# A change to a kernel

A Trainium2 kernel in Tile. Each change is traced through the code before it is run; then its result is given, and at the end why.

## The inputs

From the reference program:

~~~python
D_MODEL = 2048
BATCH = 1
SEQ = 256
DEPTH = 4
N_MIXERS = 3
EPS = 1e-6
A_GROUPS = ((128, 1), (512, 4), (2048, 16))
A_N_GROUPS = 3
A_HEADS_PER_GROUP = 8
A_HEAD_DIM = 128
A_WIDTH = A_HEADS_PER_GROUP * A_HEAD_DIM
A_QKV_COLS = 3 * A_N_GROUPS * A_WIDTH
A_IN_COLS = A_QKV_COLS + A_WIDTH
A_ROT_DIM = A_HEAD_DIM // 4
A_ROPE_THETA = 500000.0
A_BLOCK = 128
B_WIDTH = D_MODEL
B_CONV_WIDTH = 31
B_IN_COLS = 3 * B_WIDTH
C_QK_DIM = 256
C_HEADS = D_MODEL // C_QK_DIM
C_V_DIM = 2 * C_QK_DIM
C_QK_WIDTH = C_HEADS * C_QK_DIM
C_V_WIDTH = C_HEADS * C_V_DIM
C_IN_COLS = 2 * C_QK_WIDTH + 2 * C_V_WIDTH
C_CHUNK = 128
C_ROPE_THETA = 10000.0
N_A = (DEPTH + 2) // 3
N_B = (DEPTH + 1) // 3
N_C = DEPTH // 3
kernel_name = "hybrid_dilated_conv_retention_trunk"
_drawn_inputs = setup_inputs
def setup_inputs(seed: int = 0) -> dict:
    key = jax.random.key(seed)
    ks = jax.random.split(key, 16)
    f32 = jnp.float32
    def dense(k, shape, fan_in):
        return jax.random.normal(k, shape, f32) * (fan_in ** -0.5)
    x = jax.random.normal(ks[0], (BATCH, SEQ, D_MODEL), f32)
    offset = jax.random.randint(ks[1], (BATCH, 1), 0, 4096, dtype=jnp.int32)
    positions = (jnp.arange(SEQ, dtype=jnp.int32)[None, :] + offset).astype(jnp.int32)
    norm_w = 1.0 + 0.02 * jax.random.normal(ks[2], (DEPTH, D_MODEL), f32)
    final_norm_w = 1.0 + 0.02 * jax.random.normal(ks[3], (D_MODEL,), f32)
    a_w_in = dense(ks[4], (N_A, D_MODEL, A_IN_COLS), D_MODEL)
    a_w_out = dense(ks[5], (N_A, A_WIDTH, D_MODEL), A_WIDTH)
    b_w_in = dense(ks[6], (N_B, D_MODEL, B_IN_COLS), D_MODEL)
    b_conv_w = dense(ks[7], (N_B, B_CONV_WIDTH, B_WIDTH), B_CONV_WIDTH)
    b_conv_b = 0.01 * jax.random.normal(ks[8], (N_B, B_WIDTH), f32)
    b_ln_w = 1.0 + 0.02 * jax.random.normal(ks[9], (N_B, B_WIDTH), f32)
    b_ln_b = 0.01 * jax.random.normal(ks[10], (N_B, B_WIDTH), f32)
    b_w_out = dense(ks[11], (N_B, B_WIDTH, D_MODEL), B_WIDTH)
    c_w_in = dense(ks[12], (N_C, D_MODEL, C_IN_COLS), D_MODEL)
    c_w_out = dense(ks[13], (N_C, C_V_WIDTH, D_MODEL), C_V_WIDTH)
    return {"x": x, "positions": positions, "norm_w": norm_w, "final_norm_w": final_norm_w,
            "a_w_in": a_w_in, "a_w_out": a_w_out,
            "b_w_in": b_w_in, "b_conv_w": b_conv_w, "b_conv_b": b_conv_b,
            "b_ln_w": b_ln_w, "b_ln_b": b_ln_b, "b_w_out": b_w_out,
            "c_w_in": c_w_in, "c_w_out": c_w_out}
def setup_inputs(seed=0):
    import zlib
    import numpy as np
    out = dict(_drawn_inputs(seed))
    spreads = {}
    factors = {'final_norm_w': 2.944, 'b_conv_b': 5.45, 'b_ln_w': 5.218, 'b_ln_b': 8.0}
    for name, (base, spread) in spreads.items():
        noise = np.random.default_rng([zlib.crc32(name.encode()), seed]).standard_normal(out[name].shape)
        drawn = base * np.exp(spread * noise) if base else spread * noise
        out[name] = __import__('jax').numpy.asarray(drawn.astype(out[name].dtype))
    for name, factor in factors.items():
        out[name] = (out[name] * factor).astype(out[name].dtype)
    return out
~~~

## The kernel

This version passes the check below. Parts that the changes do not touch are left out, as marked.

~~~python
import math
from collections import deque
from contextlib import ExitStack
import numpy as np
import concourse.bass as bass
from concourse import mybir
from concourse._compat import with_exitstack
F32 = mybir.dt.float32
F32R = mybir.dt.float32r
I32 = mybir.dt.int32
AF = mybir.ActivationFunctionType
OP = mybir.AluOpType
PSUM = bass.MemoryType.PSUM
D = 2048
S = 256
KT = D // 128
EPS = 1e-6
NEG = -1e30
A_GCOLS = 3072
A_QKV = 9216
TAPS = 31
BUD = 4.7
BUD2 = 5.5
LOV = 46
PAD = TAPS - 1
NH_C = 8
TWO_PI = 2.0 * math.pi
PI_LO = 3.1415925
CW1 = 6.28125
CW2 = float(np.float32(math.floor((TWO_PI - CW1) * 2.0 ** 17) / 2.0 ** 17))
CW3 = float(np.float32(TWO_PI - CW1 - CW2))
MAGIC = 12582912.0
class Piece:
    def __init__(self, src, kk, n, mm, after=None, before=None, lo="v", budget=3.0):
        self.src, self.kk, self.n = src, kk, n
        self.mm, self.after, self.before, self.lo, self.budget = mm, after, before, lo, budget
        self.prep = None
@with_exitstack
def tile_hybrid_trunk(ctx: ExitStack, tc, x, positions, norm_w, final_norm_w, a_w_in, a_w_out,
                      b_w_in, b_conv_w, b_conv_b, b_ln_w, b_ln_b, b_w_out, c_w_in, c_w_out,
                      ident_d, mask_d, decay_d, freq_d, out):
    nc = tc.nc
    T, V, A, G = nc.tensor, nc.vector, nc.scalar, nc.gpsimd
    glob = ctx.enter_context(tc.tile_pool(name="glob", bufs=1))
    wpool = ctx.enter_context(tc.tile_pool(name="w", bufs=3))
    psum = ctx.enter_context(tc.tile_pool(name="psum", bufs=1, space=PSUM))
    ctx.enter_context(tc.manual_schedule())
    def ps_acc():
        return psum.tile([128, 512], F32, name="ps_acc", tag="acc", bufs=4)
    def ps_s():
        return psum.tile([128, 512], F32, name="ps_s", tag="s", bufs=2)
    def ps_t():
        return psum.tile([128, 512], F32, name="ps_t", tag="t", bufs=2)
    ident = glob.tile([128, 128], F32, name="ident")
    ones = glob.tile([128, 128], F32, name="ones")
    eps = glob.tile([128, 1], F32, name="eps")
    masks = glob.tile([128, 768], F32, name="masks")
    nw = glob.tile([128, KT, 4], F32, name="nw")
    bw = glob.tile([128, KT, 34], F32, name="bw")
    ropeA = glob.tile([32, 2, S], F32, name="ropeA")
    ropeC = glob.tile([128, 2, S], F32, name="ropeC")
    rstd = glob.tile([128, S], F32, name="rstd")
    rstd_p = glob.tile([128, S], F32, name="rstd_p")
    rcol = glob.tile([128, 2], F32, name="rcol")
    ssq = glob.tile([128, 2, S], F32, name="ssq")
    freq = glob.tile([128, 4], F32, name="freq")
    X = [glob.tile([128, 2, S], F32, name=f"x{i}") for i in range(8)]
    XHL = [glob.tile([128, 2, 2, S], F32R, name=f"xhl{i}") for i in range(8)]
    side, slow, rare = deque(), deque(), deque()
    scope = {}
    def open_scope(name, ntmp=5):
        def f():
            scope["ntmp"] = ntmp
            flush()
            if "stack" in scope:
                scope["stack"].close()
            st = ExitStack()
            scope["stack"] = st
            scope["pool"] = st.enter_context(tc.tile_pool(name=name, bufs=1, reuse_waits="tile"))
        return f
    def lt(shape, dt, tag, bufs=1):
        return scope["pool"].tile(shape, dt, name=tag, tag=tag, bufs=bufs)
    def tmp(shape):
        return lt(shape, F32, "tmp", scope["ntmp"])
    def push(cost, fn, brk=False, front=False):
        (side.appendleft if front else side.append)((cost, fn, brk))
    def pop(budget, avail):
        done = False
        while side and avail > 0 and (side[0][0] <= budget or not done):
            c, fn, brk = side.popleft()
            fn()
            done = True
            budget -= c
            avail -= 1
            if brk:
                break
    def flush():
        while side or slow or rare:
            for q in (slow, rare):
                if q:
                    q.popleft()()
            if side:
                side.popleft()[1]()
    def mm_ws(np_, p, kts, hold, xs, nb=1):
        def f(wh, wl):
            if p == 0:
                hold["ps"] = [ps_acc() for _ in range(nb)]
            last = p == np_ - 1
            kk = len(kts)
            order = [(nt, i) for nt in range(2 * nb) for i in range(kk)]
            if hold.get("kouter") and p == 0:
                order = [(nt, i) for i in range(kk) for nt in range(2 * nb)]
            for nt, i in order:
                xh, xl = xs(kts[i])
                ps = hold["ps"][nt // 2][:, (nt % 2) * S:(nt % 2 + 1) * S]
                w_h = wh[:, i, nt * 128:(nt + 1) * 128]
                w_l = wl[:, i, nt * 128:(nt + 1) * 128]
                st = p == 0 and nt % 2 == 0 and i == 0
                T.matmul(ps, w_h, xh, start=st, stop=False, skip_group_check=True)
                T.matmul(ps, w_h, xl, start=False, stop=False, skip_group_check=True)
                T.matmul(ps, w_l, xh, start=False, stop=last and i == kk - 1, skip_group_check=True)
        return f
    def mm_xs2(np_, p, kts, hold, xs):
        def f(wh, wl):
            if p == 0:
                hold["ps"] = [ps_acc()]
            kk = len(kts)
            for t in range(2):
                for i in range(kk):
                    ps = hold["ps"][0][:, t * 256:(t + 1) * 256]
                    xh, xl = (v[:, t * 128:(t + 1) * 128] for v in xs(kts[i]))
                    T.matmul(ps, xh, wh[:, i, :], start=p == 0 and t == 0 and i == 0, stop=False,
                             skip_group_check=True)
                    T.matmul(ps, xh, wl[:, i, :], start=False, stop=False, skip_group_check=True)
                    T.matmul(ps, xl, wh[:, i, :], start=False, stop=p == np_ - 1 and i == kk - 1,
                             skip_group_check=True)
        return f
    def mm_xs(np_, p, kts, hold, xs):
        def f(wh, wl):
            if p == 0:
                hold["ps"] = [ps_acc(), ps_acc()]
            kk = len(kts)
            order = [(i, t) for i in range(kk) for t in range(2)]
            if p == np_ - 1:
                order = [(i, t) for t in range(2) for i in range(kk)]
            for i, t in order:
                ps = hold["ps"][t]
                xh, xl = (v[:, t * 128:(t + 1) * 128] for v in xs(kts[i]))
                T.matmul(ps, xh, wh[:, i, :], start=p == 0 and i == 0, stop=False)
                T.matmul(ps, xh, wl[:, i, :], start=False, stop=False)
                T.matmul(ps, xl, wh[:, i, :], start=False, stop=p == np_ - 1 and i == kk - 1)
        return f
    def x_of(kt):
        return XHL[kt // 2][:, kt % 2, 0], XHL[kt // 2][:, kt % 2, 1]
    pieces = []
    def wslab(w, kt0, kk, c0, n):
        return w[kt0 * 128:(kt0 + kk) * 128, c0:c0 + n].rearrange("(k p) n -> p k n", p=128)
    def chunk_ws(w, c0, nk, after, xs=x_of, kt0=0, before=None, lo=lambda p: "v", budget=3.0, hold=None,
                 mm=None):
        hold = {} if hold is None else hold
        mm = mm or mm_ws
        np_ = nk // 8
        for p in range(np_):
            kts = list(range(p * 8, p * 8 + 8))
            pieces.append(Piece(wslab(w, kt0 + p * 8, 8, c0, 256), 8, 256, mm(np_, p, kts, hold, xs),
                                after=(lambda: after(hold["ps"][0])) if p == np_ - 1 else None,
                                before=before if p == 0 else None, lo=lo(p), budget=budget))
    def group_ws(w, c0, nk, after, xs, before=None, budget=3.0, lo=lambda p: "v"):
        holds = [{}, {}]
        np_ = nk // 4
        for p in range(np_):
            kts = list(range(p * 4, p * 4 + 4))
            for e in range(2):
                def done(e=e):
                    for b in range(2):
                        after(c0 // 256 + 2 * e + b, holds[e]["ps"][b])
                pieces.append(Piece(wslab(w, p * 4, 4, c0 + e * 512, 512), 4, 512,
                                    mm_ws(np_, p, kts, holds[e], xs, nb=2),
                                    after=done if p == np_ - 1 else None,
                                    before=before if p == 0 and e == 0 else None, lo=lo(p), budget=budget))
    def defer_first(n0, s1, s2, last=1):
        pieces[n0 + last].prep = s1
        def f(after=pieces[n0 + last].after):
            s2()
            after()
        pieces[n0 + last].after = None
        pieces[n0 + last + 1].prep = f
    def chunk_xs(w, c0, nk, after, xs=x_of, before=None, budget=3.0):
        hold = {}
        np_ = nk // 4
        for p in range(np_):
            kts = list(range(p * 4, p * 4 + 4))
            pieces.append(Piece(wslab(w, p * 4, 4, c0, 512), 4, 512, mm_xs(np_, p, kts, hold, xs),
                                after=(lambda: after(hold["ps"])) if p == np_ - 1 else None,
                                before=before if p == 0 else None, budget=budget))
    def row2(r):
        return r[:, None, :].to_broadcast([128, 2, S])
    def v3(ap):
        return ap.rearrange("p (n t) -> p n t", n=2)
    def norm_stats(perm_in, want_perm, want_col):
        def s1():
            ps = ps_t()
            for j in range(2):
                T.matmul(ps[:, 0:S], ones, ssq[:, j], start=j == 0, stop=j == 1)
            dst = rstd_p if perm_in else rstd
            A.activation(dst, ps[:, 0:S], AF.Sqrt, bias=eps)
            V.reciprocal(dst, dst)
            if want_perm and not perm_in:
                V.tensor_copy(rstd_p.rearrange("p (a b m) -> p a b m", a=4, b=4),
                              rstd.rearrange("p (m b a) -> p a b m", b=4, a=4))
        def s2():
            src = rstd_p if want_perm else rstd
            ps = ps_t()
            for t in range(2):
                T.transpose(ps[:, t * 128:(t + 1) * 128], src[:, t * 128:(t + 1) * 128], ident)
            V.tensor_copy(rcol, ps[:, 0:S].rearrange("p (t q) -> p t q", t=2)[:, :, 0])
        return s1, (s2 if want_col else None)
    def accum_ssq(c, sq):
        if c == 0:
            G.tensor_copy(ssq, sq)
        else:
            G.tensor_tensor(ssq, ssq, sq, op=OP.add)
    late = {}
    def new_x(c, ps, layer, perm):
        V.tensor_tensor(X[c], v3(ps), X[c], op=OP.add)
        if layer is None:
            return
        w = [nw[:, 2 * c + j, layer:layer + 1] for j in range(2)]
        hold = {}
        def hi():
            if perm:
                xw = hold["xw"] = tmp([128, 2, S])
                for j in range(2):
                    A.activation(xw[:, j].rearrange("p (a b m) -> p a b m", a=4, b=4),
                                 X[c][:, j].rearrange("p (m b a) -> p a b m", b=4, a=4), AF.Copy, scale=w[j])
                A.activation(XHL[c][:, :, 0], xw, AF.Copy)
            else:
                for j in range(2):
                    A.activation(XHL[c][:, j, 0], X[c][:, j], AF.Copy, scale=w[j])
            hold["sq"] = tmp([128, 2, S])
            A.activation(hold["sq"], X[c], AF.Square)
        def lo():
            if perm:
                V.tensor_tensor(XHL[c][:, :, 1], hold["xw"], XHL[c][:, :, 0].bitcast(F32), op=OP.subtract)
            else:
                for j in range(2):
                    V.scalar_tensor_tensor(XHL[c][:, j, 1], X[c][:, j], w[j], XHL[c][:, j, 0].bitcast(F32),
                                           op0=OP.mult, op1=OP.subtract)
            accum_ssq(c, hold["sq"])
        def both(prev):
            if prev:
                prev()
            hi()
        prev = late.pop("lo", None)
        if c < 7:
            late["lo"] = lo
            slow.append(lambda: both(prev))
        else:
            while slow:
                slow.popleft()()
            both(prev)
            lo()
    def rope_tables(dst, P, pos, f, sgn):
        a = tmp([128, S])[:P]
        n = tmp([128, S])[:P]
        V.tensor_scalar(a, pos, f, None, op0=OP.mult)
        V.tensor_scalar(n, a, 1.0 / TWO_PI, MAGIC, op0=OP.mult, op1=OP.add)
        V.tensor_scalar(n, n, MAGIC, None, op0=OP.subtract)
        for c in (CW1, CW2, CW3):
            V.scalar_tensor_tensor(a, n, -c, a, op0=OP.mult, op1=OP.add)
        V.tensor_scalar(a, a, PI_LO, -PI_LO, op0=OP.min, op1=OP.max)
        A.activation(n, a, AF.Sin, scale=0.5)
        A.activation(dst[:, 1], a, AF.Sin)
        V.tensor_tensor(n, n, n, op=OP.mult)
# ... lines 275 to 277 left out
    def load_pos(perm):
        pi = lt([128, S], I32, "tmp", scope["ntmp"])
        A.dma_start(pi, bass.AP(tensor=positions.tensor, offset=positions.offset, ap=[[0, 128], [1, S]]))
        pf = tmp([128, S])
        if perm:
            V.tensor_copy(pf.rearrange("p (a b m) -> p a b m", a=4, b=4),
                          pi.rearrange("p (m b a) -> p a b m", b=4, a=4))
        else:
            V.tensor_copy(pf, pi)
        return pf
    tc_open = []
    def layer_a(L, wi, wo, first, next_layer, final):
        st = {}
        VT, QK, ZT, OT = {}, {}, {}, {}
        def enter():
            open_scope("start" if first else f"a{L}", 7)()
            if first:
                start()
        def start():
# ... lines 297 to 302 left out
            for c4 in range(4):
                for t in range(2):
                    for a in range(2):
                        src = bass.AP(tensor=x.tensor, offset=x.offset + (2 * t + a) * D + c4 * 512,
                                      ap=[[4 * D, 4], [16 * D, 16], [1, 512]])
                        nc.sync.dma_start(xin[c4][a * 64:(a + 1) * 64, t, :], src)
                if c4 < 3:
                    load(c4)
# ... lines 311 to 316 left out
            B_ = {}
            def prep(c4):
# ... lines 319 to 325 left out
                for c in (2 * c4, 2 * c4 + 1):
# ... lines 327 to 330 left out
                    for j in range(2):
                        w = nw[:, 2 * c + j, L:L + 1]
                        V.scalar_tensor_tensor(XHL[c][:, j, 1], p3[:, j], w, XHL[c][:, j, 0].bitcast(F32),
                                               op0=OP.mult, op1=OP.subtract)
            def keep(c4):
                for c in (2 * c4, 2 * c4 + 1):
                    p3 = v3(B_[c])
                    sq = tmp([128, 2, S])
                    A.activation(sq, B_[c], AF.Square)
                    accum_ssq(c, sq)
                    for j in range(2):
                        V.tensor_copy(X[c][:, j].rearrange("p (m b a) -> p a b m", b=4, a=4),
                                      p3[:, j].rearrange("p (a b m) -> p a b m", a=4, b=4))
# ... lines 344 to 365 left out
        def params():
            pos, par = {}, []
            for h in range(2):
# ... lines 369 to 374 left out
                par.append(t)
            def turn(h):
                ps = ps_t()
                for i in range(8):
                    T.transpose(ps[:, i * 34:(i + 1) * 34], par[h][:, i * 128:(i + 1) * 128], ident[:34, :34])
                V.tensor_copy(bw[:, h * 8:(h + 1) * 8], ps[:, 0:272].rearrange("p (k c) -> p k c", c=34))
# ... lines 381 to 387 left out
        def after_v(g, half):
            def f(ps):
                v = lt([128, 2, 512], F32, "v", 7)
                VT[g, half] = v
                A.activation(v[:, 0], ps[0], AF.Copy, scale=rcol[:, 0:1])
                V.tensor_scalar(v[:, 1], ps[1], rcol[:, 1:2], None, op0=OP.mult)
            return f
        def after_qk(g, w, hp):
            def f(ps):
                q = lt([128, 2, S], F32, "qk", 8)
                QK[g, w, hp] = q
                V.tensor_tensor(q, v3(ps), row2(rstd_p), op=OP.mult)
                sw = tmp([128, 2, S])[:32]
                V.stream_shuffle(sw, q[:32], [(i + 16) % 32 for i in range(32)])
                G.tensor_tensor(q[:32], q[:32], ropeA[:, 0:1].to_broadcast([32, 2, S]), op=OP.mult)
                G.tensor_tensor(sw, sw, ropeA[:, 1:2].to_broadcast([32, 2, S]), op=OP.mult)
                G.tensor_tensor(q[:32], q[:32], sw, op=OP.add)
            return f
        def attention(hp):
            units = [(h, qt) for h in range(2) for qt in range(2)]
            U = {}
            scale = 128.0 ** -0.5
            def scores(u):
# ... lines 411 to 428 left out
                U[u] = p
            def turn(u):
                p = U[u]
                ps = ps_t()
                for b in range(4):
                    T.transpose(ps[:, b * 128:(b + 1) * 128], p[:, b * 128:(b + 1) * 128], ident)
                pt = tmp([128, 512])
                A.activation(pt, ps, AF.Copy)
                U[u] = pt
            def values(u):
# ... lines 439 to 447 left out
                blocks = [(0, 0, g0), (0, 1, g0 + 128), (1, qt, g1), (2, qt, g1 + 128)]
                for n, (g, kt, b) in enumerate(blocks):
                    T.matmul(ps, VT[g, hd // 4][:, kt, cs], pt[:, b:b + 128], start=n == 0, stop=n == 3)
                A.activation(o[:, h, qt * 128:(qt + 1) * 128], ps, AF.Copy)
            for n in range(7):
                def group(n=n):
                    if n >= 3:
                        values(units[n - 3])
                    if 2 <= n < 6:
                        turn(units[n - 2])
                    if n < 4:
                        scores(units[n])
                push(2.9, group, brk=True)
        def after_gate(hp):
            def f(ps):
                g = lt([128, 2, S], F32, "g", 3)
                V.tensor_tensor(g, v3(ps), row2(rstd_p), op=OP.mult)
                def z():
                    A.activation(g, g, AF.Silu)
                    zf = tmp([128, 2, S])
                    for h in range(2):
                        V.tensor_tensor(zf[:, h].rearrange("p (m b a) -> p a b m", b=4, a=4),
                                        OT[hp, "o"][:, h].rearrange("p (a b m) -> p a b m", a=4, b=4),
                                        g[:, h].rearrange("p (a b m) -> p a b m", a=4, b=4), op=OP.mult)
                    z_ = lt([128, 2, 2, S], F32R, "v", 7)
                    ZT[hp] = z_
                    A.activation(z_[:, :, 0], zf, AF.Copy)
                    V.tensor_tensor(z_[:, :, 1], zf, z_[:, :, 0].bitcast(F32), op=OP.subtract)
                push(1.5, z, front=hp < 3)
            return f
        s1, s2 = norm_stats(first, True, True)
        n0 = len(pieces)
        for i, (half, g) in enumerate((h, g) for h in range(2) for g in range(3)):
            chunk_xs(wi, g * A_GCOLS + 2048 + half * 512, KT, after_v(g, half), before=enter if i == 0 else None)
        defer_first(n0, s1, s2, 3)
        def qk(hp):
            for g in range(3):
                for w in range(2):
                    af = after_qk(g, w, hp)
                    if g == 2 and w == 1:
                        def af(ps, af=af):
                            af(ps)
                            attention(hp)
                    chunk_ws(wi, g * A_GCOLS + w * 1024 + hp * 256, KT, af)
        def gate(hp):
            chunk_ws(wi, A_QKV + hp * 256, KT, after_gate(hp), budget=4.6)
        for hp in range(4):
            qk(hp)
        for hp in range(4):
            gate(hp)
        def z_of(kt):
            return ZT[kt // 2][:, kt % 2, 0], ZT[kt // 2][:, kt % 2, 1]
        if not final:
            for c in range(8):
                chunk_ws(wo, c * 256, 8, lambda ps, c=c: new_x(c, ps, next_layer, False), xs=z_of,
                         before=flush if c == 0 else None, hold={"kouter": c == 0})
            return
        fin = {}
        def turn_x(c):
            def f():
                ps = ps_t()
                for j in range(2):
                    for t in range(2):
                        T.transpose(ps[:, (j * 2 + t) * 128:(j * 2 + t + 1) * 128],
                                    X[c][:, j, t * 128:(t + 1) * 128], ident)
                A.activation(X[c], ps, AF.Copy)
            return f
        def prep():
            for c in range(8):
                push(1.5, turn_x(c))
        pieces[n0].prep = prep
        def evict(c, t, ps):
            y = fin["y", c, t] = lt([128, 512], F32, "qk", 8)
            for e in range(2):
                V.tensor_tensor(y[:, e * 256:(e + 1) * 256].rearrange("p (j f) -> p j f", j=2),
                                ps[:, e * 256:(e + 1) * 256].rearrange("p (j f) -> p j f", j=2),
                                X[2 * c + e][:, :, t * 128:(t + 1) * 128], op=OP.add)
            A.activation(tmp([128, 512]), y, AF.Square, accum_out=fin["s"][:, t, c:c + 1])
            if c < 3:
                G.tensor_tensor(y, y, fin["fw", c // 2][:, c % 2], op=OP.mult)
        def finish(t):
            r = lt([128, 2], F32, "yr", 2)
            V.tensor_reduce(r[:, 0:1], fin["s"][:, t], mybir.AxisListType.X, OP.add)
            A.activation(r[:, 1:2], r[:, 0:1], AF.Sqrt, bias=eps, scale=1.0 / D)
            V.reciprocal(r[:, 1:2], r[:, 1:2])
            for c in (0, 2, 1, 3):
# ... lines 534 to 536 left out
                elif c == 0:
                    A.activation(y, y, AF.Copy, scale=r[:, 1:2])
                else:
                    V.tensor_scalar(y, y, r[:, 1:2], None, op0=OP.mult)
                nc.sync.dma_start(out[0, t * 128:(t + 1) * 128, c * 512:(c + 1) * 512], y)
        def after_out(c):
            def f(ps):
                for t in range(2):
                    evict(c, t, ps[t])
                    if c == 3:
                        finish(t)
            return f
        def enter_out():
            flush()
            fin["s"] = lt([128, 2, 4], F32, "ys")
            A.activation(lt([128, 1], F32, "warm"), eps, AF.Sqrt)
            for e in range(2):
                fw = fin["fw", e] = lt([128, 2, 512], F32, "v", 7)
                nc.sync.dma_start(fw, bass.AP(tensor=final_norm_w.tensor, offset=final_norm_w.offset + e * 1024,
                                              ap=[[0, 128], [1, 1024]]))
        for c in range(4):
            chunk_xs(wo, c * 512, 8, after_out(c), xs=z_of, before=enter_out if c == 0 else None)
    def layer_b(L, wi, wo, next_layer):
        CT, GT, ZT = {}, {}, {}
        ln = {}
        HEAD = 4
        def tok(ps, t):
            return ps[:, t * 256:(t + 1) * 256]
        def turn(src, dst):
            ps = ps_acc()
            for j in range(2):
                for t in range(2):
                    T.transpose(ps[:, j * S + t * 128:j * S + (t + 1) * 128], src[:, t, j * 128:(j + 1) * 128], ident)
            A.activation(dst, v3(ps), AF.Copy)
        def after_glu(c):
            def f(ps):
                sg = lt([128, 2, 256], F32, "sg", 2)
                for t in range(2):
                    A.activation(sg[:, t], tok(ps, t), AF.Sigmoid, scale=rcol[:, t:t + 1])
                ln["sg", c] = sg
            return f
        def after_val(c):
            def f(ps):
                sg = ln.pop(("sg", c))
                def m_():
                    for t in range(2):
                        V.scalar_tensor_tensor(sg[:, t], tok(ps, t), rcol[:, t:t + 1], sg[:, t],
                                               op0=OP.mult, op1=OP.mult)
                def t_():
                    u = lt([128, 2, PAD + S], F32, "u", 4)
                    G.memset(u[:, :, 0:PAD], 0.0)
                    turn(sg, u[:, :, PAD:])
                    conv(c, u)
                if c == 0:
                    m_()
                else:
                    slow.append(m_)
                slow.append(t_)
            return f
        def conv(c, u):
            ct = lt([128, 2, S], F32, "big", 19)
            CT[c] = ct
            st = {}
            def taps(k):
                def f():
                    if k == 0:
                        st["ps"] = [(ps_t if c % 2 else ps_s)() for _ in range(2)]
                    acc = [b[:, 0:S] for b in st["ps"]]
                    for j in range(2):
                        w = bw[:, 2 * c + j, k:k + 1]
                        src = u[:, j, k:k + S]
                        if k == 0:
                            A.activation(acc[j], src, AF.Identity, bias=bw[:, 2 * c + j, 31:32], scale=w)
                        else:
                            V.scalar_tensor_tensor(ct[:, j] if k == TAPS - 1 else acc[j], src, w, acc[j],
                                                   op0=OP.mult, op1=OP.add)
                return f
            for k in range(TAPS):
                push(0.78 if k else 0.1, taps(k))
                if k == 16 and c > 0:
                    push(0.0, lambda: rare.append(lambda: moments(c - 1)))
            if c == 7:
                layernorm()
        def add_to(key, src):
            if key in ln:
                G.tensor_tensor(ln[key], ln[key], src, op=OP.add)
            else:
                ln[key] = lt([128, 2, S], F32, key)
                G.tensor_copy(ln[key], src)
        D = {}
        def sq1(c, eng=None):
            D[c] = tmp([128, 2, S])
            (eng or G).tensor_tensor(D[c], CT[c], row2(ln["shift"]), op=OP.subtract)
        def sq2(c):
            A.activation(D[c], D[c], AF.Square)
        def sq3(c):
            add_to("lsq", D.pop(c))
        def moments(c):
            add_to("lsum", CT[c])
            if c == HEAD - 1:
                def mean():
                    ps = ln["ps"] = ps_acc()
                    for j in range(2):
                        T.matmul(ps[:, 0:S], ones, ln["lsum"][:, j], start=j == 0, stop=j == 1)
                def keep():
                    ln["shift"] = lt([128, S], F32, "shift")
                    A.activation(ln["shift"], ln["ps"][:, 0:S], AF.Copy, scale=8.0 / HEAD)
                rare.append(mean)
                rare.append(keep)
                for k in range(HEAD + 2):
                    def stage(k=k):
                        if k >= 2:
                            sq3(k - 2)
                        if 1 <= k <= HEAD:
                            sq2(k - 1)
                        if k < HEAD:
                            sq1(k)
                    rare.append(stage)
            elif c >= HEAD:
                for fn in (sq1, sq2, sq3):
                    rare.append(lambda fn=fn: fn(c))
        def layernorm():
            def st1():
                while rare:
                    rare.popleft()()
                sq1(7, V)
                sq2(7)
            def st2():
                for key, last in (("lsum", CT[7]), ("lsq", D[7])):
                    ps = ln["p" + key] = ps_acc()
                    for n, src in enumerate((ln[key][:, 0], ln[key][:, 1], last[:, 0], last[:, 1])):
                        T.matmul(ps[:, 0:S], ones, src, start=n == 0, stop=n == 3)
            def st3():
                mu = ln["mu"] = lt([128, S], F32, "mu")
                A.activation(mu, ln["plsum"][:, 0:S], AF.Copy)
                d = tmp([128, S])
                V.tensor_tensor(d, mu, ln["shift"], op=OP.subtract)
                V.tensor_tensor(d, d, d, op=OP.mult)
                r = ln["r"] = lt([128, S], F32, "lr")
                V.tensor_tensor(r, ln["plsq"][:, 0:S], d, op=OP.subtract)
                V.tensor_scalar(r, r, 0.0, None, op0=OP.max)
                A.activation(r, r, AF.Sqrt, bias=eps)
                V.reciprocal(r, r)
            push(1.0, st1, brk=True)
            push(1.0, st2, brk=True)
            push(2.0, st3, brk=True)
            def n1(c):
                (V if c < 2 else G).tensor_tensor(CT[c], CT[c], row2(ln["mu"]), op=OP.subtract)
                V.tensor_tensor(CT[c], CT[c], row2(ln["r"]), op=OP.mult)
            def n2(c):
                for j in range(2):
                    kt = 2 * c + j
                    A.activation(CT[c][:, j], CT[c][:, j], AF.Silu, bias=bw[:, kt, 33:34],
                                 scale=bw[:, kt, 32:33])
            def n3(c):
                V.tensor_tensor(CT[c], CT[c], GT[c], op=OP.mult)
                zh, zl = (lt([128, 2, S], F32R, "big", 19) for _ in range(2))
                ZT[c] = (zh, zl)
                A.activation(zh, CT[c], AF.Copy)
            def n4(c):
                zh, zl = ZT[c]
                V.tensor_tensor(zl, CT[c], zh.bitcast(F32), op=OP.subtract)
            def group(n):
                def f():
                    if n >= 2:
                        n4(n - 2)
                    if 1 <= n < 9:
                        n3(n - 1)
                    if n < 8:
                        n1(n)
                        n2(n)
                    if n >= 2:
                        ln["z"] = n - 2
                return f
            for n in range(10):
                push(2.0, group(n))
        def after_gate(c):
            def f(ps):
                sg = lt([128, 2, 256], F32, "sg", 2)
                for t in range(2):
                    A.activation(sg[:, t], tok(ps, t), AF.Silu, scale=rcol[:, t:t + 1])
                def t_():
                    GT[c] = lt([128, 2, S], F32, "big", 19)
                    turn(sg, GT[c])
                slow.append(t_)
            return f
        s1, s2 = norm_stats(False, False, True)
        n0 = len(pieces)
        def lo(p):
            return "g" if 6 <= len(pieces) - n0 < LOV else "v"
        for c in range(8):
            chunk_ws(wi, 2048 + c * 256, KT, after_glu(c), before=open_scope(f"b{L}") if c == 0 else None,
                     lo=lo, budget=BUD, mm=mm_xs2)
            chunk_ws(wi, c * 256, KT, after_val(c), lo=lo, budget=BUD, mm=mm_xs2)
        defer_first(n0, s1, s2)
        for c in range(8):
            chunk_ws(wi, 4096 + c * 256, KT, after_gate(c), lo=lo, budget=BUD2, mm=mm_xs2)
        def z_of(kt):
            return ZT[kt // 2][0][:, kt % 2], ZT[kt // 2][1][:, kt % 2]
        def ready():
            while slow:
                slow.popleft()()
            while ln.get("z", -1) < 1:
                side.popleft()[1]()
        for g in range(2):
            group_ws(wo, g * 1024, KT, lambda c, ps: new_x(c, ps, next_layer, False), z_of,
                     before=ready if g == 0 else None, budget=5.0)
    def layer_c(L, wi, wo, next_layer):
        st, ZT = {}, {}
        def enter():
            open_scope(f"c{L}")()
            st["rope"] = lt([128, 2, S], F32, "rope")
        def fold():
            for i in range(2):
                V.tensor_tensor(st["rope"][:, i], ropeC[:, i], rstd, op=OP.mult)
        def after_qk(h, w):
            def f(ps):
                o = lt([128, 2, S], F32, "qk", 3)
                st[w, h] = o
                m1 = tmp([128, 2, S])
                m2 = tmp([128, 2, S])
                V.tensor_tensor(m1, v3(ps), st["rope"][:, 0:1].to_broadcast([128, 2, S]), op=OP.mult)
                V.tensor_tensor(m2, v3(ps), st["rope"][:, 1:2].to_broadcast([128, 2, S]), op=OP.mult)
                V.tensor_tensor(o[:, 0], m1[:, 0], m2[:, 1], op=OP.subtract)
                V.tensor_tensor(o[:, 1], m1[:, 1], m2[:, 0], op=OP.add)
                if w == 0:
                    dc = lt([128, 384], F32, "dec", 2)
                    A.dma_start(dc, decay_d[h])
                    st["d", h] = dc
            return f
        def split(x, shape, tag):
            hi, lo = lt(shape, F32R, tag + "h"), lt(shape, F32R, tag + "l")
            A.activation(hi, x, AF.Copy)
            V.tensor_tensor(lo, x, hi.bitcast(F32), op=OP.subtract)
            return hi, lo
        def after_v(h):
            def f(ps):
                v = lt([128, 2, 512], F32, "v")
                m = lt([128, 4], F32, "vm", 2)
                for t in range(2):
                    A.activation(v[:, t], ps[t], AF.Copy, scale=rcol[:, t:t + 1], accum_out=m[:, t:t + 1])
                V.tensor_scalar(m[:, 2:4], m[:, 0:2], 1.0 / 512, None, op0=OP.mult)
                for t in range(2):
                    V.tensor_scalar(v[:, t], v[:, t], m[:, 2 + t:3 + t], None, op0=OP.subtract)
                st["v", h] = v
                retention(h)
            return f
        def after_gate(h):
            def f(ps):
                g = st["g", h] = lt([128, 2, 512], F32, "g")
                for t in range(2):
                    A.activation(g[:, t], ps[t], AF.Silu, scale=rcol[:, t:t + 1])
                if h == 7:
                    gated(h)
            return f
        def retention(h):
            def r0():
                st["vs", h] = split(st.pop(("v", h)), [128, 2, 512], "v")
            def r1():
                q, k = st.pop((0, h)), st.pop((1, h))
                ps = ps_s()
                for d in range(2):
                    T.matmul(ps[:, 0:256], k[:, d, 0:128], q[:, d, :], start=d == 0, stop=d == 1,
                             skip_group_check=True)
                for d in range(2):
                    T.matmul(ps[:, 256:384], k[:, d, 128:256], q[:, d, 128:256], start=False, stop=d == 1,
                             skip_group_check=True)
                s_ = lt([128, 384], F32, "s")
                V.tensor_tensor(s_, ps[:, 0:384], st.pop(("d", h)), op=OP.mult)
                st["s", h] = split(s_, [128, 384], "s")
            def r2():
                (vh, vl), (sh, sl) = st.pop(("vs", h)), st.pop(("s", h))
                o = st["o", h] = [ps_t(), ps_t()]
                for t in range(2):
                    for j in range(t + 1):
                        c = j * 256 + (t - j) * 128
                        for n, (a, b) in enumerate(((sh, vh), (sh, vl), (sl, vh))):
                            T.matmul(o[t], a[:, c:c + 128], b[:, j], start=j == 0 and n == 0,
                                     stop=j == t and n == 2)
                r = st["r", h] = lt([128, 4], F32, "ro", 2)
                for t in range(2):
                    A.activation(tmp([128, 512]), o[t], AF.Square, accum_out=r[:, t:t + 1])
                A.activation(r[:, 2:4], r[:, 0:2], AF.Sqrt, bias=eps, scale=1.0 / 512)
                V.reciprocal(r[:, 2:4], r[:, 2:4])
            push(1.3, r0)
            push(2.5, r1, brk=True)
            push(2.9, r2, brk=True)
            if h < 7:
                gated(h)
        def gated(h):
            def r3():
                g, o, r = st["g", h], st.pop(("o", h)), st.pop(("r", h))
                for t in range(2):
                    V.scalar_tensor_tensor(g[:, t], o[t], r[:, 2 + t:3 + t], g[:, t], op0=OP.mult, op1=OP.mult)
            def r4():
                g = st.pop(("g", h))
                for half in range(2):
                    ps = ps_s()
                    for j in range(2):
                        for t in range(2):
                            c = half * 256 + j * 128
                            T.transpose(ps[:, j * S + t * 128:j * S + (t + 1) * 128], g[:, t, c:c + 128], ident)
                    z_ = ZT[2 * h + half] = lt([128, 2, 2, S], F32R, "z", 6)
                    A.activation(z_[:, :, 0], v3(ps), AF.Copy)
                    V.tensor_tensor(z_[:, :, 1], v3(ps), z_[:, :, 0].bitcast(F32), op=OP.subtract)
            push(2.5, r3, brk=True)
            push(2.5, r4, brk=True)
        s1, s2 = norm_stats(False, False, True)
        def head(h, before):
            chunk_ws(wi, h * 256, KT, after_qk(h, 0), before=before)
            chunk_ws(wi, 2048 + h * 256, KT, after_qk(h, 1))
            parts = [lambda: chunk_xs(wi, 8192 + h * 512, KT, after_gate(h)),
                     lambda: chunk_xs(wi, 4096 + h * 512, KT, after_v(h))]
            for f in parts if h < 7 else parts[::-1]:
                f()
        def outp(p):
            def z_of(kt):
                z = ZT[4 * p + kt // 2]
                return z[:, kt % 2, 0], z[:, kt % 2, 1]
            need = 4 * p + 3
            for c in range(8):
                nl = next_layer if p == 3 else None
                chunk_ws(wo, c * 256, 8, lambda ps, c=c, nl=nl: new_x(c, ps, nl, True), xs=z_of, kt0=8 * p,
                         before=(lambda: ensure(need)) if c == 0 else None, hold={"kouter": c == 0 and p == 3})
        def ensure(i):
            while i not in ZT:
                side.popleft()[1]()
# ... lines 864 to 874 left out
    N = len(pieces)
    raw, split = {}, {}
    def load(i):
        if i < N:
            p = pieces[i]
            raw[i] = wpool.tile([128, p.kk, p.n], F32, name="raw", tag="raw", bufs=3)
            nc.sync.dma_start(raw[i], p.src)
    def cut(i, parts=1):
        if i < N:
            p = pieces[i]
            wh = wpool.tile([128, p.kk, p.n], F32R, name="wh", tag="wh", bufs=3)
            wl = wpool.tile([128, p.kk, p.n], F32R, name="wl", tag="wl", bufs=3)
# ... lines 887 to 894 left out
    for i in range(N):
# ... lines 896 to 905 left out
        if p.prep:
            p.prep()
        avail, waiting = len(side), (len(slow), len(rare))
        if p.after:
            p.after()
        pop(p.budget, avail)
        for q, n in zip((slow, rare), waiting):
            if n and q:
                q.popleft()()
    flush()
    scope["stack"].close()
_INS = ["x", "positions", "norm_w", "final_norm_w", "a_w_in", "a_w_out", "b_w_in", "b_conv_w", "b_conv_b",
# ... lines 918 to 921 left out
    tok = (idx % 16) * 16 + ((idx // 16) % 4) * 4 + idx // 64
    dist = tok[:, None] - tok[None, :]
    def band(window, dil):
        return (dist >= 0) & (dist <= window) & (dist % dil == 0)
# ... lines 926 to 938 left out
    def inv(rot, theta):
        e = -np.arange(0, rot, 2, dtype=np.float32) / np.float32(rot)
        return np.power(theta, e.astype(np.float64)).astype(np.float32)
# ... lines 942 to 948 left out
def kernel(**inputs):
# ... lines 950 to 954 left out
    for name, a in [(n, inputs[n]) for n in _INS] + list(_constants().items()):
        a = np.ascontiguousarray(a)
        arrays[f"in_{name}_dram"] = a
        args.append(nc.dram_tensor(f"in_{name}_dram", a.shape, mybir.dt.from_np(a.dtype), kind="ExternalInput").ap())
    args.append(nc.dram_tensor("out_0_dram", (1, S, D), F32, kind="ExternalOutput").ap())
# ... lines 960 to 964 left out
~~~

## The check

Each version is built for the chip and then run in the instruction-level simulator with its race detector on. The run must end, and the outputs must be finite and agree with the reference within bounds. A version can fail by a data race, a semaphore race, a deadlock, NaN or inf, wrong values, a read of memory that it has not written, or a refusal by the build. The simulator fills memory that was never written with NaN and refuses most reads of bytes that still belong to an earlier tile. Tile gives a tile its slot at its first write; tiles of one tag take their slots in the order in which the code first writes them, while other ready work may be reordered; a deadlock over slots is found when the kernel is built. The race detector takes semaphore waits and drains, with what follows from them, as order. Queue order serves between TensorE's matmuls and transposes, except in the row-tile case below; on another engine it does not order a compute instruction's write after an earlier compute instruction's read, whatever the distance. It also counts as data races, when nothing orders them, two engines on one PSUM bank and 32-partition quadrant, reads included; two matmuls from different row tiles of one tiling mode into one bank and quadrant; and two Pool instructions in which different Q7 cores both read or both write the same 16 partitions, the cores being counted from each operand's start partition. A wait on an engine's compute instruction covers its earlier compute instructions. Most reads of SBUF or PSUM bytes last written under another tensor's name are refused, padding included.

## Change 1, to the kernel above

~~~diff
--- before.py
+++ after.py
@@ -19,9 +19,10 @@
 A_GCOLS = 3072
 A_QKV = 9216
 TAPS = 31
-BUD = 4.7
+BUD = 5.0
 BUD2 = 5.5
 LOV = 46
+NARROW = 4
 PAD = TAPS - 1
 NH_C = 8
 TWO_PI = 2.0 * math.pi
@@ -185,14 +186,14 @@
             after()
         pieces[n0 + last].after = None
         pieces[n0 + last + 1].prep = f
-    def chunk_xs(w, c0, nk, after, xs=x_of, before=None, budget=3.0):
+    def chunk_xs(w, c0, nk, after, xs=x_of, before=None, lo=lambda p: "v", budget=3.0):
         hold = {}
         np_ = nk // 4
         for p in range(np_):
             kts = list(range(p * 4, p * 4 + 4))
             pieces.append(Piece(wslab(w, p * 4, 4, c0, 512), 4, 512, mm_xs(np_, p, kts, hold, xs),
                                 after=(lambda: after(hold["ps"])) if p == np_ - 1 else None,
-                                before=before if p == 0 else None, budget=budget))
+                                before=before if p == 0 else None, lo=lo(p), budget=budget))
     def row2(r):
         return r[:, None, :].to_broadcast([128, 2, S])
     def v3(ap):
@@ -561,40 +562,41 @@
         ln = {}
         HEAD = 4
         def tok(ps, t):
-            return ps[:, t * 256:(t + 1) * 256]
+            return ps[t] if isinstance(ps, list) else ps[:, t * 256:(t + 1) * 256]
         def turn(src, dst):
             ps = ps_acc()
             for j in range(2):
                 for t in range(2):
                     T.transpose(ps[:, j * S + t * 128:j * S + (t + 1) * 128], src[:, t, j * 128:(j + 1) * 128], ident)
             A.activation(dst, v3(ps), AF.Copy)
-        def after_glu(c):
+        def after_glu(c, n):
             def f(ps):
-                sg = lt([128, 2, 256], F32, "sg", 2)
+                sg = lt([128, 2, 512], F32, "sg", 2)[:, :, :256 * n]
                 for t in range(2):
                     A.activation(sg[:, t], tok(ps, t), AF.Sigmoid, scale=rcol[:, t:t + 1])
                 ln["sg", c] = sg
             return f
-        def after_val(c):
+        def after_val(c, n):
             def f(ps):
                 sg = ln.pop(("sg", c))
                 def m_():
                     for t in range(2):
                         V.scalar_tensor_tensor(sg[:, t], tok(ps, t), rcol[:, t:t + 1], sg[:, t],
                                                op0=OP.mult, op1=OP.mult)
-                def t_():
-                    u = lt([128, 2, PAD + S], F32, "u", 4)
+                def t_(e):
+                    u = lt([128, 2, PAD + S], F32, "u", 5)
                     G.memset(u[:, :, 0:PAD], 0.0)
-                    turn(sg, u[:, :, PAD:])
-                    conv(c, u)
+                    turn(sg[:, :, e * 256:(e + 1) * 256], u[:, :, PAD:])
+                    conv(c + e, u)
                 if c == 0:
                     m_()
                 else:
                     slow.append(m_)
-                slow.append(t_)
+                for e in range(n):
+                    slow.append(lambda e=e: t_(e))
             return f
         def conv(c, u):
-            ct = lt([128, 2, S], F32, "big", 19)
+            ct = lt([128, 2, S], F32, "big", 18)
             CT[c] = ct
             st = {}
             def taps(k):
@@ -690,7 +692,7 @@
                                  scale=bw[:, kt, 32:33])
             def n3(c):
                 V.tensor_tensor(CT[c], CT[c], GT[c], op=OP.mult)
-                zh, zl = (lt([128, 2, S], F32R, "big", 19) for _ in range(2))
+                zh, zl = (lt([128, 2, S], F32R, "big", 18) for _ in range(2))
                 ZT[c] = (zh, zl)
                 A.activation(zh, CT[c], AF.Copy)
             def n4(c):
@@ -712,25 +714,29 @@
                 push(2.0, group(n))
         def after_gate(c):
             def f(ps):
-                sg = lt([128, 2, 256], F32, "sg", 2)
-                for t in range(2):
-                    A.activation(sg[:, t], tok(ps, t), AF.Silu, scale=rcol[:, t:t + 1])
-                def t_():
-                    GT[c] = lt([128, 2, S], F32, "big", 19)
-                    turn(sg, GT[c])
-                slow.append(t_)
+                sg = lt([128, 2, 512], F32, "sg", 2)
+                for t in range(2):
+                    A.activation(sg[:, t], ps[t], AF.Silu, scale=rcol[:, t:t + 1])
+                def t_(e):
+                    GT[c + e] = lt([128, 2, S], F32, "big", 18)
+                    turn(sg[:, :, e * 256:(e + 1) * 256], GT[c + e])
+                for e in range(2):
+                    slow.append(lambda e=e: t_(e))
             return f
         s1, s2 = norm_stats(False, False, True)
         n0 = len(pieces)
         def lo(p):
             return "g" if 6 <= len(pieces) - n0 < LOV else "v"
-        for c in range(8):
-            chunk_ws(wi, 2048 + c * 256, KT, after_glu(c), before=open_scope(f"b{L}") if c == 0 else None,
+        for c in range(NARROW):
+            chunk_ws(wi, 2048 + c * 256, KT, after_glu(c, 1), before=open_scope(f"b{L}") if c == 0 else None,
                      lo=lo, budget=BUD, mm=mm_xs2)
-            chunk_ws(wi, c * 256, KT, after_val(c), lo=lo, budget=BUD, mm=mm_xs2)
+            chunk_ws(wi, c * 256, KT, after_val(c, 1), lo=lo, budget=BUD, mm=mm_xs2)
         defer_first(n0, s1, s2)
-        for c in range(8):
-            chunk_ws(wi, 4096 + c * 256, KT, after_gate(c), lo=lo, budget=BUD2, mm=mm_xs2)
+        for c in range(NARROW, 8, 2):
+            chunk_xs(wi, 2048 + c * 256, KT, after_glu(c, 2), lo=lo, budget=BUD)
+            chunk_xs(wi, c * 256, KT, after_val(c, 2), lo=lo, budget=BUD)
+        for c in range(0, 8, 2):
+            chunk_xs(wi, 4096 + c * 256, KT, after_gate(c), lo=lo, budget=BUD2)
         def z_of(kt):
             return ZT[kt // 2][0][:, kt % 2], ZT[kt // 2][1][:, kt % 2]
         def ready():
~~~

### Trace

**Step 1. Hunks in order.**
- Constants: `BUD` 4.7 to 5.0, and new `NARROW = 4`. This alters how many taps each piece issues.
- `chunk_xs` gains `lo`, passed to `Piece`.
- `tok` accepts a list of two PSUM tiles.
- `after_glu`: `sg` becomes [128,2,512], sliced to `256 * n`, tag "sg", 2 slots.
- `after_val`: `t_(e)` runs once per 256-column half; tag "u" goes 4 to 5 slots.
- Tag "big" goes 19 to 18 in `conv`, `n3` and the gates.
- `after_gate`: 512 columns, two deferred turns.
- Loops: channels 0-3 stay narrow (`mm_xs2`, one "acc" tile, 2 pieces per chunk). Channels 4-7 and all gates use `chunk_xs` (two "acc" tiles, 4 pieces per chunk).

**Step 2. Does SBUF still hold scope b?** Per partition, `glob` is about 63,968 bytes: X 16,384, XHL 32,768, the rest about 14,816. `w` is 9 x 8,192 = 73,728. Scope b: sg 8,192, u 5 x 2,288 = 11,440, big 18 x 2,048 = 36,864, tmp 10,240, lsum and lsq 4,096, shift, mu and lr 3,072; sum 73,904. The total is 211,600. The Trainium skill (SBUF) gives about 208 KiB usable. About 1,200 bytes remain; rounding each u to 2,304 adds 80. It fits on the printed tiles.

**Step 3. Are shapes and values right?** `mm_xs` writes `ps[t]` as [128 tokens, 512 columns], a full 2 KiB bank, with `start` only at p=0, i=0 of each bank. No second group shares the bank. For c=4, `sg[:, :, 0:256]` feeds `conv(4)` and 256:512 feeds `conv(5)`; the weight columns start at `c * 256`, so halves and channels match. A narrow `sg` leaves its upper half unwritten, and `t_(0)` reads only 0:256. Values close here.

`lo="g"` with an 8 KiB [128,4,512] piece goes through `cut`, whose body is left out; nothing printed decides against it.

**Step 4. When do things run?** The main loop calls `pop(p.budget, avail)`, then pops one entry of `slow` and one of `rare` if each was nonempty before `after`. Number pieces from n0. Narrow: 0-15. glu4 16-19, val4 20-23, glu6 24-27, val6 28-31. Gates 0, 2, 4, 6: 32-35, 36-39, 40-43, 44-47.

First trips: val0 ends at 3, `t_` pops at 4, and conv0 is issued in 5-9 (7 taps, then 6 each, as 6 x 0.78 = 4.68). conv1 is pushed at 9 and runs in 10-14. conv2 tap 0 fits at 14, the rest 15-19. conv3 ends at 24. Piece 25 has nothing, and conv4 is pushed at its end.

Middle: conv4 runs 26-30, with conv5 tap 0 at 30. Piece 31 issues taps 1-6. From 32, `BUD2=5.5` admits seven taps (5.46): 7-13, 14-20, 21-27. Piece 35 issues 28-30 and conv6 taps 0-3.

End: conv6 taps go 4-10, 11-17, 18-24 in 36-38. Piece 39 issues 25-30 plus conv7 tap 0. conv7 goes 1-7, 8-14, 15-21, 22-28 in 40-43. Piece 44 issues 29, 30, then `st1` and breaks. Piece 45 issues `st2` and breaks. Piece 46 issues `st3`.

**Step 5. Does "big" fit in 18?** By 47, GT0-GT5 and all eight CT are written: 14 tiles. Piece 47 issues groups 0 and 1, so zh0 makes 15. GT0 is last read in that `n3(0)`. `ready` turns GT6 and GT7, then group 2 runs `n4(0)` (zl0), freeing CT0 before zh1. The peak does not exceed 18 live tiles. `n3(0)` at 47 finds GT0, written at 36. Closed.

**Step 6. Do the sg and u slots hold?** sg for gate 4 is made at 43 and last read at 45; the gate-6 sg is made at 47. The u of conv4 and conv5 appear at 25 and 26, those of conv6 and conv7 at 33 and 34, with conv3 finished at 24. Five slots suffice.

**Step 7. Do four "acc" slots suffice?** At 24, val4 holds two and glu6 takes two: four. `m_` is popped at the end of 24 before any turn, which frees val4's pair. Turns come at 25 and 26. `mean` takes one at 30 beside val6's two, and `keep` reads it at 31. At 32, val6 and gate 0 make four, and `m_` frees two before the turns at 33 and 34. These trips close.

Now the last stretch. At 44, gate 6 p=0 takes two, `hold["ps"] = [ps_acc(), ps_acc()]`; their readers are issued in `after_gate` at 47. At the end of 44, gate 4's `t_(0)` turns GT4 and its tile is read at once. At 45, `st2` takes two more: `ps = ln["p" + key] = ps_acc()` for lsum and lsq. Their readers are in `st3` at 46. Four are now live.

Still in 45, `slow` holds gate 4's `t_(1)`, nonempty before the piece, so it is popped: `turn` calls `ps_acc()` and transposes into a fifth tile.

**Step 8. Can any slot free itself?** Gate 6's pair needs pieces 46 and 47's matmuls, behind these transposes on TensorE. plsum needs `A.activation(mu, ln["plsum"]...)`, issued on ScalarE after `turn`'s `A.activation(dst, v3(ps), AF.Copy)`, which waits for the transposes. plsq is read by VectorE after `d`, which needs `mu`. The Trainium skill (PSUM) calls the ScalarE queue strict FIFO. In code order this is a cycle: transposes wait on a slot, the slot on `mu`, `mu` on the copy, the copy on the transposes.

Could reordering rescue it? If `st3` were moved ahead of the blocked turn, plsum would free. The kernel enters `tc.manual_schedule()`, which points to issue in the written order. That point is the remaining doubt.

**Step 9. Did the earlier layout avoid this?** Narrow gates held one "acc" tile, so gate 1 + `st2` 2 + turn 1 = 4. The widening to two makes five, consistent with the old constant of 4.

**Step 10. Other places.** In `ready`, the turns of GT6 and GT7 run after gate 6 and `st3` have released their tiles, and `group_ws` then takes four with no later "acc" user in `side`. No new race appears: the memset of u on GpSimd and the turn's write touch disjoint columns, and Tile tracks them.

**Step 11. Forecast.** Space, values, "big", "sg" and "u" close. The fault met first is the fifth "acc" tile at piece 45, a slot cycle through ScalarE that should be found when the kernel is built. Only a reordering, such as of `st3` ahead of the turn, would let it pass.

Verdict before the run: it deadlocks (chance of passing: 27 in 100).

### Result

The version deadlocked.

~~~text
DeadlockException: Deadlock detected!
Tile ps_acc_7770 (needed by I-7771, InstMatmult from kernel.py::570) is waiting for a slot of tag 'acc' of pool 'psum' (bufs=4); all of that tag's slots are held by ps_acc_7676, ps_acc_7677, ps_acc_7759, ps_acc_7764.
Tile raw_7804 (needed by I-7805, InstDMACopy from kernel.py::887) is waiting for a slot of tag 'raw' (without tag= or offset=, a tile's tag is its name) of pool 'w' (bufs=3); all of that tag's slots are held by raw_7655, raw_7706, raw_7757.
If the tiles on a line above must be live at the same time, raise bufs= for their tag or give some of them another tag.
  line 966, in kernel: with _tile.TileContext(nc) as tc:
~~~

## Trying a fix

Steps 7 and 8 found it: `ps_acc_7770` is the fifth tile, wanted by `turn` (line 570); gate 6 holds 7676 and 7677, `st2` holds 7759 and 7764. The `raw_7804` line follows. `st2` must leave "acc"; both "s" slots are idle after conv6, ahead of `st2`.

~~~diff
--- before.py
+++ after.py
@@ -666,5 +666,5 @@
             def st2():
                 for key, last in (("lsum", CT[7]), ("lsq", D[7])):
-                    ps = ln["p" + key] = ps_acc()
+                    ps = ln["p" + key] = ps_s()
                     for n, src in enumerate((ln[key][:, 0], ln[key][:, 1], last[:, 0], last[:, 1])):
                         T.matmul(ps[:, 0:S], ones, src, start=n == 0, stop=n == 3)
~~~

At piece 45 "acc" now holds gate 6's pair and one turn tile, three of four. The two sums fill both "s" slots, whose last readers, conv6's taps, precede `st2`; `st3` frees them and no later code of this layer takes "s". PSUM stays at eight banks and SBUF is unchanged. What remains is a fault hidden by the build's early stop: the left-out `cut` with wide pieces on GpSimd, or a "big" or "tmp" slot. Chance of passing: 85 in 100.

The patched version passed the check.

The run confirms the cure: the build no longer stops and the check passes, though the patched version was not run on a chip. Change 1 is kept whole, and the only new slot wait in this layer is on conv6's taps, which are issued six or more pieces before `st2`; the next user of "s" in a later layer now waits for the reads in `st3` instead. "`st2` must leave "acc"" is too strong: both sums in the two halves of one "acc" bank would count 2 + 1 + 1 = 4. `mean` and `keep` also span two pieces, but peak at three tiles.

## Why change 1 failed

A tag's live tiles may not exceed its slots, and `ps_acc` gives "acc" `bufs=4`. In the first kernel `st2` also falls in piece 45 and `st3` in 46, but gate 6 is two pieces long: it ends in 45, `after_gate` reads its one tile before `st2`, and its `turn` is popped after `st3`. The most live there is gate 7's one and the two sums: 1 + 2 = 3.

On a chip. The build stops while the instructions are being ordered, so no program exists and nothing reaches a chip.

The trace in hindsight. The forecast was right. Step 7 decided it, with the cycle of step 8. Recounted: conv6 ends and conv7 tap 0 runs in piece 39, taps 22-28 in 43, 29, 30 and `st1` in 44, `st2` in 45, with gate 6's pair taken in 44. The space sum of step 2 (211,600 bytes) holds as well. Step 9 is false, though it does not touch the verdict: its 1 + 2 + 1 = 4 never occurs in the first kernel, where no turn lies between `st2` and `st3`. The widening not only added a tile but also, with two turns per gate, left one to be popped right after `st2`. The doubt of step 8, that `st3` might be moved ahead of the turn, is settled: the build kept the order and stopped. Step 3's `cut` rested on left-out lines and played no part.

To carry over. When a chunk is widened so that its accumulator takes two slots of a shared PSUM tag, recount that tag's live tiles in every piece where deferred work also allocates from it, above all where tiles written in one deferred step are read only in a later one.
